# A change to a kernel

A Trainium2 kernel in Tile. Each change is traced through the code before it is run; then its result is given, and at the end why.

## The inputs

From the reference program:

~~~python
D_MODEL = 1024
BATCH = 1
SEQ = 1024
DEPTH = 2
GRID_W = 64
CTX_LEN = 256
D_MIX = D_MODEL
N_GROUPS = 4
GROUP_W = D_MIX // N_GROUPS
NA_HEADS = 4
NA_HEAD_DIM = GROUP_W // NA_HEADS
NA_WIN_R_MAX = 8
NA_WIN_C = 16
POOL_WINDOWS = (2, 4, 8, 16)
POOL_CH = GROUP_W // len(POOL_WINDOWS)
FNO_GROUPS = 4
FNO_CH = GROUP_W // FNO_GROUPS
MLA_HEADS = 4
MLA_NOPE = 64
MLA_ROPE = 32
MLA_V = GROUP_W // MLA_HEADS
MLA_Q_RANK = 256
MLA_KV_RANK = 128
ROPE_BASE = 10000.0
Q_BLOCK = 128
PROJ_SIZES = (GROUP_W, GROUP_W, GROUP_W, GROUP_W, GROUP_W, MLA_Q_RANK, MLA_KV_RANK, MLA_ROPE)
D_IN = 5 * GROUP_W + MLA_Q_RANK + MLA_KV_RANK + MLA_ROPE
N_EXPERTS = 16
EC_CAPACITY_FACTOR = 2
D_EXPERT = 1024
EPS = 1e-6
kernel_name = 'hybrid_diffusion_parallel_head_groups'
~~~

The reference program's inputs, by name, type and shape:

~~~text
x: float32 [1, 1024, 1024]
c: float32 [1, 1024]
ctx: float32 [1, 256, 1024]
c_ctx: float32 [1024]
ada_w: float32 [2, 1024, 6144]
ada_b: float32 [2, 6144]
norm1_g: float32 [2, 1024]
norm2_g: float32 [2, 1024]
w_in: float32 [2, 1024, 1696]
na_bias: float32 [2, 4, 15, 31]
pool_w: float32 [2, 4, 64, 64]
pool_scale: float32 [2, 256]
fno_w: float32 [2, 256, 256]
mla_q_norm: float32 [2, 256]
mla_w_uq: float32 [2, 256, 384]
mla_kv_norm: float32 [2, 128]
mla_w_uk: float32 [2, 128, 256]
mla_w_uv: float32 [2, 128, 256]
grp_norm: float32 [2, 4, 256]
w_out: float32 [2, 1024, 1024]
router_w: float32 [2, 1024, 16]
exp_w_gate: float32 [2, 16, 1024, 1024]
exp_w_up: float32 [2, 16, 1024, 1024]
exp_w_down: float32 [2, 16, 1024, 1024]
final_norm: float32 [1024]
~~~

## The kernel

This version passes the check below. Parts that the changes do not touch are left out, as marked.

~~~python
import itertools
import numpy as np
import concourse.bass as bass
import concourse.tile as tile
from concourse import mybir
from concourse.masks import make_identity
F32 = mybir.dt.float32
F32R = mybir.dt.float32r
I32 = mybir.dt.int32
BF16 = mybir.dt.bfloat16
AF = mybir.ActivationFunctionType
ALU = mybir.AluOpType
# ... lines 13 to 15 left out
D = 1024
# ... lines 17 to 19 left out
KT = 8
H = 4
NE = 16
# ... lines 23 to 26 left out
WIN_C = 16
NEG = -1e30
AHEAD, BEHIND = (4, 12), (3, 4)
GROUPS = (0, 2), (2, 2), (4, 4), (8, 2)
NWP, NHP = 6, 31
SMALL = (16, 28), (64, 6), (256, 8), (512, 6)
# ... lines 33 to 37 left out
def f32(ap):
    return ap.bitcast(F32)
class Line:
    def __init__(self):
        self.now, self.todo = 0, []
    def add(self, gen, delay):
        self.todo.append([self.now + delay, gen])
    def run(self, due):
        for w in [w for w in self.todo if w[0] <= due]:
            d = next(w[1], self)
            if d is self:
# ... lines 49 to 53 left out
        self.run(self.now)
    def drain(self):
        while self.todo:
            self.tick()
class Kernel:
    def __init__(self, nc, tc, a, dbg=None):
        self.nc, self.tc, self.a, self.dbg = nc, tc, a, dbg or {}
        self.pending, self.delays = [[], []], ()
    def wpage(self, shape, dt=F32, name="wp"):
        return self.sb.tile(shape, dt, name=name, tag="wp", bufs=NWP)
    def half(self, shape, dt=F32, name="hp"):
        return self.sb.tile(shape, dt, name=name, tag="hp", bufs=NHP)
    def small(self, shape, dt=F32, name="sm"):
        n = int(np.prod(shape[1:])) // (2 if dt == BF16 else 1)
        size, bufs = next((z, b) for z, b in SMALL if n <= z)
        return self.sb.tile(shape, dt, name=name, tag=f"s{size}", bufs=bufs)
    def b1(self, shape, name="b1"):
        return self.ps.tile(shape, F32, name=name, tag="b1", bufs=8 - NM)
    def m1(self, shape, name="m1"):
        return self.ps.tile(shape, F32, name=name, tag="m1", bufs=NM)
# ... lines 74 to 80 stand in the diff
    def mm(self, out, l, r, start, stop):
        self.nc.tensor.matmul(out, l, r, start=start, stop=stop)
    def mm3(self, out, lh, ll, rh, rl, start, stop):
        self.mm(out, lh, rh, start, False)
        self.mm(out, lh, rl, False, False)
        self.mm(out, ll, rh, False, stop)
    def tr(self, out, src):
        p = src.shape[0]
        self.nc.tensor.transpose(out, src, self.ident[:p, :p])
    def rstd(self, *args):
        for _ in self.rstd_steps(*args):
            pass
    def rstd_steps(self, out, ss, n, width, pool=False):
        nc = self.nc
        v = self.small([128, 16], name="rs_v")[:, :n]
        nc.vector.tensor_scalar(v, ss, 1.0 / width, EPS, op0=ALU.mult, op1=ALU.add)
        r = self.small([128, 16], name="rs_r")[:, :n]
        if pool:
            nc.gpsimd.tensor_tensor(r, v, self.mhalf[:, :n], ALU.pow)
# ... lines 100 to 105 left out
        nc.vector.tensor_tensor(t, r, r, ALU.mult)
        nc.vector.tensor_tensor(t, t, v, ALU.mult)
        nc.vector.tensor_scalar(t, t, -0.5, 1.5, op0=ALU.mult, op1=ALU.add)
        nc.vector.tensor_tensor(out, r, t, ALU.mult)
    def sumsq(self, out, src, width):
        scr = self.scr
        self.nc.scalar.activation(scr[:, :width], src, AF.Square, accum_out=out)
    def brow(self, out, row, width):
        self.nc.sync.dma_start(out, bass.AP(tensor=row.tensor, offset=row.offset, ap=[[0, 128], [1, width]]))
    def setup(self):
# ... lines 116 to 122 left out
        nc.vector.tensor_tensor(self.ident2, self.ident[:, :64], self.ident[:, 64:], ALU.add)
# ... lines 124 to 129 left out
        self.cc = cs.tile([128, KT, 32], F32, name="cc")
        nc.vector.memset(self.cc, 0.0)
        o = DEPTH * V_ROWS
        for r in range(2):
            nc.scalar.activation(self.cc[:, :, r], self.vec[:, o + 8 * r:o + 8 * r + 8], AF.Silu)
    def tables(self):
# ... lines 136 to 142 left out
        self.aff = self.cst.tile([128, NT + NTC, NE], F32, name="aff")
        self.take = self.cst.tile([128, NT + NTC, NE, 5], BF16, name="take")
        rh, rl = [self.small([128, NT + NTC], BF16, name="rowp") for _ in range(2)]
        nc = self.nc
        nc.vector.tensor_copy(rh, rows)
        nc.vector.tensor_tensor(rl, rows, rh, ALU.subtract)
        for j, r in enumerate((rh, rl)):
            nc.vector.tensor_copy(self.take[:, :, :, j], r[:, :, None].to_broadcast([128, NT + NTC, NE]))
# ... lines 151 to 154 left out
        self.before = self.cst.tile([128, 128], BF16, name="before")
        self.nc.vector.tensor_scalar(self.before, self.slots, rows[:, :1], float(-BIG), op0=ALU.subtract, op1=ALU.is_gt)
    def ada(self, i, r, ahead=0):
        nc, a = self.nc, self.a
        p, w = None, {}
        for s in range(KT + ahead):
            if s < KT:
                w[s] = [self.half([128, 1024], name="ada_w") for _ in range(2)]
# ... lines 163 to 165 left out
            k = s - ahead
            if k >= 0:
                if k == 0:
                    p = self.b1([128, 512], name="ada_p")
                for j in range(4):
                    nc.tensor.matmul(p[32 * j:32 * j + 32, :], self.cc[:, k, :],
                                     w[k][j // 2][:, (j % 2) * 512:(j % 2 + 1) * 512],
                                     start=(k == 0), stop=(k == KT - 1), tile_position=(0, 32 * j))
            if s < KT + ahead - 1:
# ... lines 175 to 178 left out
        nc.vector.tensor_tensor(m, p, b, ALU.add)
# ... lines 180 to 185 left out
    def mod_feature(self, i, m):
# ... lines 187 to 194 left out
        for c in range(2):
            nc.vector.tensor_scalar(f[:, c, 1], f[:, c, 1], 1.0, None, op0=ALU.add)
            nc.vector.tensor_tensor(f[:, c, 1], f[:, c, 1], g, ALU.mult)
# ... lines 198 to 207 left out
    def take_x(self, t):
        if t in self.early:
            return self.early.pop(t)
        if t not in self.xs:
            return self.load_x(t)
        nc, x = self.nc, self.xs.pop(t)
        place, yh, yl = self.extra
        for n in range(2):
# ... lines 216 to 219 left out
            nc.vector.tensor_tensor(x[:, s], p, x[:, s], ALU.add)
        return x
    def normed(self, t0, n):
# ... lines 223 to 230 left out
        for t in range(n):
            self.nc.vector.tensor_scalar(xn[t], xn[t], r[:, t:t + 1], None, op0=ALU.mult)
        return xn
    def normed_T(self, xn, k):
        p = self.b1([128, 512], name="xT")[:, :len(xn) * 128]
        for q, x in enumerate(xn):
            self.tr(p[:, q * 128:(q + 1) * 128], x[:, k * 128:(k + 1) * 128])
        return p
    def norm1_start(self):
        n = GROUPS[0][1]
        xn = self.normed(0, n)
        o = [self.half([128, 2, 128 * n], name="xnT") for _ in range(4)]
        for k in range(KT):
# ... lines 244 to 249 left out
    def norm1(self, i, side, start, then):
        nc = self.nc
        f = self.modf[i]
        self.hT = [[self.half([128, 1024], F32R, name=f"hT{k}") for k in range(KT)],
                   [self.wpage([128, 2, 1024], F32R, name=f"hTl{k}") for k in range(4)]]
        self.hTc = [self.wpage([128, 8, 256], F32R, name=f"hTc{j}") for j in range(2)]
        for t0, n in GROUPS:
            c = int(t0 >= NT)
            if t0 == 0 and start:
                src = lambda k: start[k // 2][:, k % 2]
            else:
                src = lambda k, xn=self.normed(t0, n): self.normed_T(xn, k)
            for k in range(KT):
                p = src(k)
# ... lines 264 to 267 left out
                nc.vector.tensor_tensor(lo, y, f32(hi), ALU.subtract)
            if t0 == 0:
                then()
            else:
                next(side, None)
# ... lines 273 to 278 left out
    def proj_latent(self, i):
# ... lines 280 to 282 left out
        def load():
            for k in range(0, KT, 2):
                raw = self.half([128, 2, 416], name="wD")
                nc.sync.dma_start(raw, a["w_in"][i, k * 128:k * 128 + 256, C_QC:C_QC + 416].rearrange(
# ... lines 287 to 289 left out
                self.split(hi, lo, raw)
                w.append((hi, lo))
        def tile(t):
            p = self.m1([128, 416], name="pD")
            for k in range(KT):
                hi, lo = w[k // 2]
                self.mm3(p, self.h(0, k, t * 128, 128), self.h(1, k, t * 128, 128), hi[:, k % 2], lo[:, k % 2],
                         k == 0, k == KT - 1)
# ... lines 298 to 303 left out
    def proj_va(self, i):
# ... lines 305 to 307 left out
        def load():
            for k in range(0, KT, 4):
                raw = self.half([128, 4, 256], name="wr")
                nc.sync.dma_start(raw, self.a["w_in"][i, k * 128:k * 128 + 512, C_VA:C_VA + 256].rearrange(
# ... lines 312 to 314 left out
                self.split(hi, lo, raw)
                w.append((hi, lo))
        def pair(t0):
            self.vA.append(self.half([128, 2, H, 2, 64], F32R, name="vA"))
            for t in (t0, t0 + 1):
                p = self.m1([128, 256], name="pV")
                for k in range(KT):
                    hi, lo = w[k // 4]
                    self.mm3(p, self.h(0, k, t * 128, 128), self.h(1, k, t * 128, 128), hi[:, k % 4], lo[:, k % 4],
                             k == 0, k == KT - 1)
                v = self.vA[-1][:, t % 2]
                self.split(v[:, :, 0], v[:, :, 1], p.rearrange("p (h d) -> p h d", h=H))
        return [(load if t == 0 else None, lambda t=t: pair(t)) for t in range(0, NT + NTC, 2)]
    def proj_feat(self, i, c0, put, putc):
        nc = self.nc
        w = {}
        def load(m):
            raw = self.half([128, 8, 128], name="fr")
            nc.sync.dma_start(raw, self.a["w_in"][i, :, c0 + m * 128:c0 + (m + 1) * 128].rearrange(
# ... lines 334 to 336 left out
            self.split(hi, lo, raw)
            w[m] = hi, lo
        def compute(m):
            hi, lo = w[m]
            p = [self.m1([128, 512], name="pF") for _ in range(2)]
            for k in range(KT):
                for n in range(2):
                    self.mm3(p[n], hi[:, k], lo[:, k], self.h(0, k, n * 512, 512), self.h(1, k, n * 512, 512),
                             k == 0, k == KT - 1)
            for n in range(2):
                put(m, n * 512, p[n])
            if putc is not None:
                p = self.m1([128, 256], name="pFc")
                for k in range(KT):
                    self.mm3(p, hi[:, k], lo[:, k], self.hTc[0][:, k], self.hTc[1][:, k], k == 0, k == KT - 1)
                putc(m, 0, p)
        return [(lambda m=m: load(m), lambda m=m: compute(m)) for m in range(2)]
    def put_q(self, tiles, alloc):
        def put(m, t0, p):
            for h in (2 * m, 2 * m + 1):
# ... lines 357 to 361 left out
                self.nc.vector.scalar_tensor_tensor(q[o], p[r], 0.125, f32(q[r]), op0=ALU.mult, op1=ALU.subtract)
        return put
    def put_k(self, tiles, alloc):
        nc = self.nc
        def put(m, t0, p):
            for h in (2 * m, 2 * m + 1):
# ... lines 368 to 372 left out
                nc.vector.tensor_tensor(lo[r], p[r], f32(hi[r]), ALU.subtract)
# ... lines 374 to 376 left out
    def pool_buf(self, n):
        alloc = self.half if n == L else self.small
        u = alloc([128, n + 16], name="pu")
# ... lines 380 to 382 left out
    def pool_weights(self, i):
# ... lines 384 to 391 left out
        nc.gpsimd.tensor_tensor(w, w, sc.rearrange("p (m f) -> p m f", m=2), ALU.mult)
# ... lines 393 to 426 left out
    def fno_weights(self, i):
# ... lines 428 to 432 left out
        raw = self.half([128, 2, 512], name="fwr")
# ... lines 434 to 438 left out
        hi = self.half([128, 2, 512], F32R, name="fwh")
        lo = self.half([128, 2, 512], F32R, name="fwl")
        self.split(hi, lo, raw)
        return raw, hi, lo
    def fourier(self, i, fl, out):
        nc, a = self.nc, self.a
        raw, wh, wl = self.fw
# ... lines 446 to 516 left out
    def fourier_ctx(self, i, fl, out):
        nc, a = self.nc, self.a
        raw, wh, wl = self.fw
# ... lines 520 to 551 left out
        for _ in self.pt_steps(*args):
# ... lines 553 to 582 left out
        self.nc.vector.tensor_reduce(rs, sums, axis=AX.X, op=ALU.add)
# ... lines 584 to 666 left out
    def bias_tables(self, i, h):
        nc, a = self.nc, self.a
        raw = self.half([128, 16, 64], name="tabr")
        nc.gpsimd.memset(raw, 0.0)
        pad = a["na_pad"]
        src = bass.AP(tensor=pad.tensor, offset=pad.offset + (i * H + h) * 15 * 128, ap=[[1, 64], [128, 15], [1, 64]])
        nc.sync.dma_start(raw[0:64, 0:15], src)
        nc.sync.dma_start(raw[64:128, 1:16], src)
        for _ in range(4):
# ... lines 676 to 785 left out
    def mla_prep(self, i, ctx_q):
        nc, a = self.nc, self.a
        vo = i * V_ROWS
        raw = self.half([128, 2, 384], name="uq")
# ... lines 790 to 793 left out
        raw = self.half([128, 512], name="ukv")
# ... lines 795 to 801 left out
        for t0 in range(0, NT + NTC, 2):
            c = t0 == NT
            do_q = ctx_q or not c
            src, kr = self.tokD[t0 // 2]
            src = [src[:, t] for t in range(2)]
            if not c:
                self.rope(kr.rearrange("p t (h d) -> p t h d", h=1), 1, t0, 2)
            rows = [self.half([128, 1024], name="qkvr") for _ in range(2)]
            ss = self.small([128, 2, 2], name="ssD")
            for t in range(2):
                if do_q:
                    self.sumsq(ss[:, 0, t:t + 1], src[t][:, :256], 256)
                self.sumsq(ss[:, 1, t:t + 1], src[t][:, 256:], 128)
# ... lines 815 to 818 left out
            for t in range(2):
                if do_q:
                    nc.vector.tensor_scalar(src[t][:, :256], src[t][:, :256], rs[:, 0, t:t + 1], None, op0=ALU.mult)
                nc.vector.tensor_scalar(src[t][:, 256:], src[t][:, 256:], rs[:, 1, t:t + 1], None, op0=ALU.mult)
            lq = self.half([128, 2, 2, 256], F32R, name="lTq") if do_q else None
            lk = self.small([128, 2, 256], F32R, name="lTkv")
            for kk in range(0 if do_q else 2, 3):
                p = self.b1([128, 256], name="lT")
                for t in range(2):
                    self.tr(p[:, t * 128:(t + 1) * 128], src[t][:, kk * 128:(kk + 1) * 128])
                o = vo + (V_QN + kk if kk < 2 else V_KN)
                hi, lo = (lq[:, 0, kk], lq[:, 1, kk]) if kk < 2 else (lk[:, 0], lk[:, 1])
                self.split(hi, lo, p, self.vec[:, o:o + 1])
            for t in range(2):
                cs = slice(t * 128, (t + 1) * 128)
                row = rows[t]
                if do_q:
                    p = self.b1([128, 384], name="qp")
                    for kk in range(2):
                        self.mm3(p, lq[:, 0, kk, cs], lq[:, 1, kk, cs], wqh[:, kk], wql[:, kk], kk == 0, kk == 1)
# ... lines 839 to 850 left out
    def head_T(self, hi, lo, src, c0, scale=None):
        n = src.shape[1]
        p = self.b1([128, 512], name="hT4")
        for t in range(n):
            self.tr(p[:96, t * 128:(t + 1) * 128], src[:, t, c0:c0 + 96])
        self.split(hi[:96], lo[:96], p[:96, :n * 128], scale)
# ... lines 857 to 866 left out
    def heads(self, h):
        self.qT[h] = [self.half([128, 1024], F32R, name=f"qT{h}") for _ in range(2)]
        self.kT[h] = [self.half([128, 1024], F32R, name=f"kT{h}") for _ in range(2)]
        q, k = self.pair
        for j in range(2):
            cols = slice(512 * j, 512 * j + 512)
            for dst, src, scale in ((self.kT[h], k[j], None), (self.qT[h], q[j], MLA_SCALE)):
                self.head_T(dst[0][:, cols], dst[1][:, cols], src, 96 * (h % 2), scale)
                yield
    def prep_d(self, i, ctx_q):
# ... lines 877 to 892 left out
        yield from self.heads(0)
        self.vD = [self.half([128, 2, H, 2, 64], F32R, name=f"vD{j}") for j in range(5)]
        hd = lambda x: x.rearrange("p t (h d) -> p t h d", h=H)
        for j in (4, 0, 1, 2, 3):
            v = self.small([128, 2, 256], name="vr")
            nc.sync.dma_start(v, self.rows(2 * j, 2, 768, 1024))
            for t in range(2):
                s = hd(v)[:, t]
                self.split(self.vD[j][:, t, :, 0], self.vD[j][:, t, :, 1], s, lo_on=nc.gpsimd)
# ... lines 902 to 908 left out
    def units_d(self, i, out):
        nc, k = self.nc, self
        class Unit:
            delays = (0, 1)
            def __init__(u, h, g, q, first):
                u.h, u.g, u.q = h, g, q
                u.first = first or u
            def scores(u):
# ... lines 917 to 922 left out
                for j, (n, rh, rl) in enumerate([(512, kh[:96, c:c + 512], kl[:96, c:c + 512]) for c in (0, 512)]
# ... lines 924 to 926 left out
                    nc.vector.tensor_reduce(mx[:, j:j + 1], u.S[j], axis=AX.X, op=ALU.max)
# ... lines 928 to 930 left out
                nc.vector.tensor_reduce(u.nm, mx, axis=AX.X, op=ALU.max, negate=True)
                yield
            def exps(u):
                if u.q == 0:
                    u.sums = k.small([128, 2, 3], name="smA")
                sm = u.first.sums[:, u.q]
                u.P = k.half([128, 1024], name="PA")
                u.Pc = k.small([128, 256], name="Pc")
                for j, P in enumerate((u.P[:, :512], u.P[:, 512:], u.Pc)):
                    nc.scalar.activation(P, u.S[j], AF.Exp, bias=u.nm, accum_out=sm[:, j:j + 1])
                    yield
            def turn(u):
                if u.q == 0:
                    u.pth, u.ptl = k.wpage([128, 8, 256], F32R, name="pth"), k.wpage([128, 8, 256], F32R, name="ptl")
                    u.pch = k.small([128, 2, 256], F32R, name="pch")
                    u.pcl = k.small([128, 2, 256], F32R, name="pcl")
                f = u.first
                qq = slice(u.q * 128, (u.q + 1) * 128)
                yield from k.pt_steps(f.pth[:, :, qq], f.ptl[:, :, qq], u.P, 8)
                yield from k.pt_steps(f.pch[:, :, qq], f.pcl[:, :, qq], u.Pc, 2)
# ... lines 951 to 972 left out
    def load_wout(self, i, ahead=1):
        self.wo = []
        raw = {}
        for s in range(KT + ahead):
            if s < KT:
                raw[s] = self.half([128, 1024], name="wor")
                self.nc.sync.dma_start(raw[s], self.a["w_out"][i, s * 128:(s + 1) * 128, :])
            k = s - ahead
            if k >= 0:
                hi = self.half([128, 1024], F32R, name="woh")
                lo = self.half([128, 1024], F32R, name="wol")
                self.split(hi, lo, raw.pop(k), lo_on=self.nc.gpsimd)
                self.wo.append((hi, lo))
            yield
    def prep(self, i, P, d=None):
        nc = self.nc
        ct = self.wpage([128, 2, 1024], name="ct")
        w = 768 if d else 1024
        nc.sync.dma_start(ct[:, :, :w], self.cat[2 * P * 128:(2 * P + 2) * 128, :w].rearrange("(t p) f -> p t f", p=128))
        if d:
            for _ in range(4):
# ... lines 994 to 997 left out
        src = [[ct[:, t, g * 256:(g + 1) * 256] for g in range(4)] for t in range(2)]
        for t in range(2):
            for g in range(w // 256):
                self.sumsq(ss[:, t, g:g + 1], src[t][g], 256)
                yield
        if d:
            o = next(iter(d.values()))
            for t in range(2):
                src[t][3] = o[:, t]
                self.sumsq(ss[:, t, 3:], src[t][3], 256)
# ... lines 1008 to 1010 left out
        for _ in self.rstd_steps(rs.rearrange("p a b -> p (a b)"), ss.rearrange("p a b -> p (a b)"), 8, 256, True):
            yield 4
        for t in range(2):
            for g in range(4):
                v = ct[:, t, g * 256:(g + 1) * 256]
                if d:
                    nc.vector.tensor_scalar(v, src[t][g], rs[:, t, g:g + 1], None, op0=ALU.mult)
# ... lines 1018 to 1023 left out
        hi, lo = [[self.half([128, 4, 256], F32R, name="cT") for _ in range(2)] for _ in range(2)]
# ... lines 1025 to 1028 left out
        for k in range(-1, KT // 2 + 1):
            if k + 1 < KT // 2:
# ... lines 1031 to 1034 left out
            for q in range(2 * k, 2 * k + 2) if 0 <= k < KT // 2 else ():
                nc.scalar.activation(hi[q // 4][:, q % 4], p[k][:, q % 2], AF.Copy, scale=gain(q))
            for q in range(2 * k - 2, 2 * k) if k >= 1 else ():
                nc.vector.scalar_tensor_tensor(lo[q // 4][:, q % 4], p[k - 1][:, q % 2], gain(q), f32(hi[q // 4][:, q % 4]),
                                               op0=ALU.mult, op1=ALU.subtract)
            yield
        self.cT[P] = hi, lo
        for t in range(2):
            x = self.wpage([128, 2, 1024], name="xm")
            nc.sync.dma_start(x[:, 0], self.tile_of(self.xin, 2 * P + t))
            self.xm[2 * P + t] = x
    def vectors(self, i, c):
# ... lines 1047 to 1055 left out
        nc.vector.scalar_tensor_tensor(a2, a2, 1.0, g2, op0=ALU.add, op1=ALU.mult)
        yield
    def merge(self, i, with_ctx):
        nc, a = self.nc, self.a
        self.slot = self.small([128, NT, NE], name="slot")
        self.slot_c = self.small([128, NTC, NE], name="slotc") if with_ctx else None
        rw = self.small([128, KT, 32], name="rw")
        nc.gpsimd.memset(rw, 0.0)
        nc.sync.dma_start(rw[:, :, :16], a["router_w"][i].rearrange("(k p) e -> p k e", p=128))
        def mix(t, h2T):
            p = [self.m1([128, 512], name="mixp") for _ in range(2)]
# ... lines 1067 to 1069 left out
            for m in range(2):
                ws = slice(m * 512, (m + 1) * 512)
                for k in range(KT):
                    self.mm3(p[m], ch[k // 4][:, k % 4, c], cl[k // 4][:, k % 4, c], self.wo[k][0][:, ws], self.wo[k][1][:, ws],
                             k == 0, k == KT - 1)
                    line.tick()
                line.add(residual(t, p, m, ss, h2T), 1)
        def residual(t, p, m, ss, h2T):
# ... lines 1078 to 1080 left out
            nc.vector.tensor_tensor(mg[:, s], p[m], gt1[:, s], ALU.mult)
            nc.vector.tensor_tensor(x[:, s], x[:, s], mg[:, s], ALU.add)
# ... lines 1083 to 1089 left out
            nc.vector.tensor_tensor(s2, ss[:, :1], ss[:, 1:], ALU.add)
            for _ in self.rstd_steps(r2, s2, 1, 1024, True):
# ... lines 1092 to 1099 left out
                nc.scalar.activation(h2T[:, 4 * j:4 * j + 4, q], tp[j], AF.Copy)
            for j in range(2):
                s = slice(j * 512, (j + 1) * 512)
                nc.vector.scalar_tensor_tensor(mg[:, s], x[:, s], r2, a2[:, s], op0=ALU.mult, op1=ALU.mult)
                late = t >= 2 * n - 2
                (nc.vector if late else nc.gpsimd).tensor_tensor(mg[:, s], mg[:, s], b2[:, s], ALU.add)
                yield 2 if late or not j else 3
            nc.sync.dma_start(self.tile_of(self.hrow, t), mg)
            turn(0)
            yield
            put(0)
            yield
            turn(1)
            yield
            put(1)
            yield
            if t % 2:
                yield from self.router(rw, h2T, t - 1)
                yield
# ... lines 1119 to 1125 stand in the diff
        with self.tc.manual_schedule(engines={E.PE, E.DVE, E.Activation}):
            for P in range(n):
                if P + 1 < n:
                    line.add(self.prep(i, P + 1), 0)
                    if P + 1 == 4:
                        line.run(line.now)
                        line.add(self.vectors(i, 1), 0)
                        line.run(line.now)
                h2T = self.wpage([128, 8, 256], name="h2T")
                for t in (2 * P, 2 * P + 1):
                    mix(t, h2T)
        if i + 1 < DEPTH:
            line.add((2 for _ in self.ada(i + 1, 0, ahead=2)), 0)
        line.drain()
    def router(self, rw, h2T, t0):
        nc = self.nc
        p = self.b1([128, 256], name="lg")
        for k in range(KT):
            s = 32 * (k % 4)
            nc.tensor.matmul(p[s:s + 32], rw[:, k], h2T[:, k], start=(k < 4), stop=(k >= 4), tile_position=(0, s))
# ... lines 1146 to 1154 left out
        nc.vector.tensor_reduce(mx, lg, axis=AX.X, op=ALU.max)
        e = self.small([128, 2, 16], name="lex")
        nc.vector.tensor_tensor(e, lg, mx[:, :, None].to_broadcast([128, 2, 16]), ALU.subtract)
# ... lines 1158 to 1160 left out
        nc.vector.tensor_reduce(mx, e, axis=AX.X, op=ALU.add)
        nc.vector.reciprocal(mx, mx)
        aff = self.aff[:, t0:t0 + 2]
        nc.vector.tensor_tensor(aff, e, mx[:, :, None].to_broadcast([128, 2, 16]), ALU.mult)
# ... lines 1165 to 1167 left out
        nc.gpsimd.tensor_tensor(rest, aff, g[0], ALU.subtract)
        nc.gpsimd.tensor_copy(g[1], rest)
        nc.gpsimd.tensor_tensor(g[2], rest, g[1], ALU.subtract)
    def lists(self, t0, n, cap):
        nc = self.nc
        full = cap == 128
        w = 64 if full else 128
        r, c = 16 * n * 128 // w, min(w, cap)
        p = self.b1([128, w], name="afT")[:r]
        for j in range(r // 32):
            u, h = j % (n // 2), j // (n // 2)
            nc.tensor.matmul(p[32 * j:32 * j + 32], self.aff[:, t0 + 2 * u:t0 + 2 * u + 2].rearrange("p t e -> p (t e)"),
                             self.ident[:, w * h:w * h + w], start=True, stop=True, tile_position=(0, 32 * j))
        cur, spare = [self.small([128, w], name="tks")[:r] for _ in range(2)]
        nc.vector.tensor_copy(cur, p)
        vals = self.small([128, c], name="tkv")[:r]
        for q in range(c // 8):
            s = slice(8 * q, 8 * q + 8)
            nc.vector.max(out=vals[:, s], in_=cur)
            if q + 1 < c // 8:
                nc.vector.match_replace(out=spare, in_to_replace=vals[:, s], in_values=cur, imm_value=-1.0)
            cur, spare = spare, cur
            yield
        if full:
            vals = yield from self.join(vals[:r // 2], vals, True)
        return vals
# ... lines 1194 to 1198 left out
    def join(self, x, y, full=False):
# ... lines 1200 to 1205 left out
        m, o = [self.small([128, 128], name="tkm")[:n, :2 * w if full else w] for _ in range(2)]
# ... lines 1207 to 1210 left out
        while d:
# ... lines 1212 to 1218 left out
    def best_four(self):
        self.best = None
        v = yield from self.lists(0, 4, CAP)
        v = yield from self.join(v[:32], v)
        self.best = yield from self.join(v[:16], v)
    def best_six(self):
        v = yield from self.lists(4, 2, CAP)
        v = yield from self.join(v[:16], v)
        while self.best is None:
            yield
        v = yield from self.join(self.best, v)
        self.best = v, v
    def best_all(self):
        v = yield from self.lists(6, 2, CAP)
        v = yield from self.join(v[:16], v)
        while type(self.best) is not tuple:
            yield
        yield from self.assign(0, NT, self.best[0], v, CAP)
        self.first = self.columns(0)
    def best_ctx(self):
        v = yield from self.lists(NT, NTC, CAPC)
        yield from self.assign(NT, NTC, v[:16], self.second(v), CAPC)
    def assign(self, t0, nt, x, y, cap):
# ... lines 1242 to 1245 left out
        nc.vector.tensor_reduce(least, m, axis=AX.X, op=ALU.min)
        d = self.small([16, 16], name="chd")
        nc.vector.tensor_scalar(d, self.ident[:16, :16], least, None, op0=ALU.mult)
# ... lines 1249 to 1257 left out
        with nc.allow_low_precision("counts up to 8"):
            nc.vector.tensor_reduce(above[:, 0], x[:, :, :16].rearrange("p t e -> p e t"), axis=AX.X, op=ALU.add)
# ... lines 1260 to 1267 left out
        nc.vector.scalar_tensor_tensor(v, pos, float(-BIG), x[:, :nt], op0=ALU.add, op1=ALU.mult)
        slot = self.slot_c if t0 else self.slot
        nc.vector.tensor_tensor(slot, v[:, :, :16], v[:, :, 16:], ALU.add)
        yield
    def columns(self, e, ctx=False):
        nc = self.nc
        t0, nt = (NT, NTC) if ctx else (0, NT)
        s = (self.slot_c if ctx else self.slot)[:, :, e:e + 1]
        hot = self.small([128, nt, 128], BF16, name="hot")
        if ctx:
            nc.vector.tensor_tensor(hot.rearrange("p t (j c) -> p t j c", c=32),
                                    s[:, :, :, None].to_broadcast([128, nt, 4, 32]),
                                    self.slots[:, None, None, :32].to_broadcast([128, nt, 4, 32]), ALU.is_equal)
        else:
            nc.vector.tensor_tensor(hot, s.to_broadcast([128, nt, 128]), self.slots[:, None, :].to_broadcast([128, nt, 128]),
                                    ALU.is_equal)
        p = self.b1([128, 5], name="tkp")
        for t in range(nt):
            self.mm(p, hot[:, t], self.take[:, t0 + t, e], t == 0, t == nt - 1)
        ii = self.small([128, 1], I32, name="tkii")
        if ctx:
            row = self.small([128, 1], name="tkfc")
            nc.vector.tensor_reduce(row, p[:, :2], axis=AX.X, op=ALU.add)
            nc.vector.tensor_tensor(ii, row, self.quarter, ALU.add)
        else:
            with nc.allow_low_precision("a row's number"):
                nc.vector.tensor_reduce(ii, p[:, :2], axis=AX.X, op=ALU.add)
            if e == NE - 1:
                self.place_of = self.small([128, 1], name="tkfc")
                nc.vector.tensor_copy(self.place_of, ii)
        g = self.small([128, 1], name="tkg")
        nc.vector.tensor_reduce(g, p[:, 2:], axis=AX.X, op=ALU.add)
        return ii, g
    def moe(self, i, with_ctx):
        nc, a = self.nc, self.a
        last = i == DEPTH - 1
        def weights():
            order = []
            for e in range(NE + 1):
                if e < NE:
# ... lines 1308 to 1321 stand in the diff
            nc.gpsimd.indirect_dma_start(out=xg, out_offset=None, in_=self.hrow[0],
                                         in_offset=bass.IndirectOffsetOnAxis(ap=idl, axis=0))
            return xg
        stream = weights()
# ... lines 1326 to 1356 stand in the diff
            for k in range(KT):
                hi, lo, raw = ready.pop(0)
                late.append((k, raw))
                for n in range(2):
# ... lines 1361 to 1408 stand in the diff
                    s = slice(n * 512, (n + 1) * 512)
                    self.split(yh[:, s], yl[:, s], y[:, s])
                self.extra = place, yh, yl
# ... lines 1412 to 1422 stand in the diff
                q = self.small([128, 256], name="gt2q")
                row = self.mods[i][1, 5 * D:6 * D]
                nc.sync.dma_start(q, bass.AP(tensor=row.tensor, offset=row.offset, ap=[[256, 4], [0, 32], [1, 256]]))
# ... lines 1426 to 1434 stand in the diff
            prep_x(cur)
        for e in range(NE):
            nxt = gather(e + 1) if e + 1 < NE else None
            if e == NE - 3:
                rows = self.half([128, 1024], name="iota")
                self.brow(rows, a["k_iota"][0], 1024)
# ... lines 1441 to 1446 stand in the diff
                gt2, gt2q = gates()
            if prev is not None:
                down(e - 1, prev)
            prep_h(cur)
            prev, cur = cur, nxt
        ready += stream
        if not last:
            self.latent = self.proj_latent(i + 1)
            self.latent[0][0]()
# ... lines 1456 to 1466 stand in the diff
        nc, a = self.nc, self.a
        fn = self.half([128, 1024], name="fn")
        self.brow(fn, a["final_norm"], 1024)
        tiles = {}
        for t0 in range(0, NT + 2, 2):
            if t0 < NT:
                ss = self.small([128, 2], name="ss1")
                tiles[t0] = ss, [self.take_x(t0 + t) for t in range(2)]
                for t in range(2):
                    self.sumsq(ss[:, t:t + 1], tiles[t0][1][t], 1024)
            if t0:
                ss, xs = tiles.pop(t0 - 2)
                r = self.small([128, 2], name="rs1")
                self.rstd(r, ss, 2, 1024, True)
                for t, x in enumerate(xs):
                    if t == 0:
                        nc.vector.scalar_tensor_tensor(x, x, r[:, :1], fn, op0=ALU.mult, op1=ALU.mult)
                    else:
                        nc.scalar.activation(x, x, AF.Copy, scale=r[:, 1:])
                        nc.gpsimd.tensor_tensor(x, x, fn, ALU.mult)
# ... lines 1487 to 1490 left out
    def layer(self, i, stop=None):
# ... lines 1492 to 1494 left out
        self.xacc, self.hrow = [[self.dr.tile([n, D], F32, name=f"{nm}{i}{n}") for n in ((L,) if last else (L, LC))]
                                for nm in ("xacc", "hrow")]
        self.cat = self.dr.tile([rows, D], F32, name=f"cat{i}")
# ... lines 1498 to 1504 left out
        def keep_heads(g, t0, n, one=False):
            o = {}
            per = 8 if one else min(n, 4)
            def put(h, t):
                j = t // per
                if j not in o:
                    o[j] = (self.wpage if one else self.half if n > 2 else self.small)([128, per, 256], name="oh")
# ... lines 1512 to 1521 left out
        if i == 0:
            start = self.norm1_start()
            ada = self.ada(0, 0)
            next(ada)
            chunks[0][0]()
            for _ in ada:
                pass
# ... lines 1529 to 1531 left out
        ada = (x for r in (1, 2) for x in self.ada(i, r, ahead=2))
        self.norm1(i, ada, start, lambda: None)
        cp = nc.scalar.activation
        fl, pu, puc = {}, {}, {}
# ... lines 1536 to 1540 left out
        def put_pl(m, t0, p):
            if t0 == 0:
                pu[m] = self.pool_buf(L)
            cp(pu[m][:, 8 + t0:8 + t0 + 512], p, AF.Copy)
# ... lines 1545 to 1565 left out
        def four():
            self.fw = self.fno_weights(i)
            yield
            yield from self.fourier(i, fl, keep(2, 0))
# ... lines 1570 to 1572 left out
        def pool():
            pw = self.pool_weights(i)
            yield
            yield from self.pool_mix(pw, [pu[0], pu[1]], L, keep(1, 0))
            if not last:
                yield from self.pool_mix(pw, [puc[0], puc[1]], LC, keep(1, NT))
# ... lines 1579 to 1581 left out
        for n, (_, compute) in enumerate(chunks):
# ... lines 1583 to 1585 left out
            next(ada, None)
            if n in side:
                next(side[n], None)
        for g in (ada, mla, fo, po):
            for _ in g:
                pass
        self.qA, self.kA, self.kAc = qa, ka, kac
        self.mixers(i, last, keep_heads, qac)
        for g, nm in enumerate("abcd"):
# ... lines 1595 to 1606 left out
    def mixers(self, i, last, keep_heads, qc):
        self.tabs = {}
        units = []
        def add(make, put_done):
# ... lines 1611 to 1616 left out
        if not last:
            add(lambda put: self.ctx_units(lambda h: (qc[h],) * 2, lambda h: self.kAc[h],
                                           lambda h: [self.vA[4][:, c, h] for c in range(2)], put),
                keep_heads(0, NT, NTC))
        a0 = add(lambda put: self.units_a(i, put), keep_heads(0, 0, NT))
        d0 = len(units)
        if not last:
# ... lines 1624 to 1629 left out
            add(lambda put: self.ctx_units(q, k, lambda h: [self.vD[4][:, c, h] for c in range(2)], put),
                keep_heads(3, NT, NTC))
        keep_d = keep_heads(3, 0, NT, True)
        d1 = add(lambda put: self.units_d(i, put), keep_d)
        for _ in self.bias_tables(i, 0):
            pass
# ... lines 1636 to 1641 left out
        late = [(d1 + 8 * h - 6, self.heads(h)) for h in range(1, H)]
        self.cT, self.xm, self.vecs = {}, {}, {}
        def vectors():
            self.own = self.vectors(i, 0)
            next(self.own)
            yield
        side += [(d1 + 18, self.load_wout(i)), (d1 + 33, vectors()), (d1 + 22, self.prep(i, 0, keep_d[0].tiles))]
        def steps(side):
            s = 0
            live = []
            while s < len(units) + 5 or live:
                live += [g for t, g in side if max(t, 0) == s]
                for g in list(live):
                    if next(g, self) is self:
# ... lines 1656 to 1658 left out
        self.pipeline(units, steps(side), steps(late))
    def run(self, stop=None):
        tc = self.tc
        with tc.tile_pool(name="cst", bufs=1) as self.cst, tc.tile_pool(name="sb", bufs=1) as self.sb, \
                tc.tile_pool(name="ps", bufs=1, space=bass.MemoryType.PSUM) as self.ps, \
                tc.tile_pool(name="dr", bufs=1, space=bass.MemoryType.DRAM) as self.dr:
            self.modf = {}
            self.mods = [self.dr.tile([2, 6 * D], F32, name=f"mods{i}") for i in range(DEPTH)]
# ... lines 1667 to 1670 left out
            for i in range(DEPTH):
                self.layer(i, stop if stop and stop[1] is None else (stop[0] if stop and stop[1] == i else None))
# ... lines 1673 to 1675 left out
def constants():
# ... lines 1677 to 1684 left out
    st = np.clip(q - WIN_C // 2, 0, 64 - WIN_C)
    m = np.where((kc >= st) & (kc < st + WIN_C), 0.0, NEG)
# ... lines 1687 to 1692 left out
    for g, w in enumerate((2, 4, 8, 16)):
# ... lines 1694 to 1708 left out
    for s, f in enumerate((np.cos, np.sin)):
# ... lines 1710 to 1712 left out
    def parts(x):
# ... lines 1714 to 1716 left out
        hi = u.astype(np.uint32).view(np.float32)
# ... lines 1718 to 1720 left out
    k["k_dft"] = np.stack([parts(np.cos(an) / 256), parts(np.sin(an) / 256)], 1)
    h = np.arange(256)
    an = 2 * np.pi * ((h[:, None] * h[None]) % 256) / 256
    k["k_dftc"] = parts(np.concatenate([np.cos(an) / 128, -np.sin(an) / 128]))
    return {n: np.ascontiguousarray(v, np.float32) for n, v in k.items()}
def arrays_of(inputs):
    f = {n: np.ascontiguousarray(v) for n, v in inputs.items()}
    pad = np.zeros((DEPTH, H, 15, 128), np.float32)
    pad[:, :, :, 48:79] = f.pop("na_bias")[:, :, :, ::-1]
    f["na_pad"] = pad
    f["x"] = np.concatenate([f["x"][0], f.pop("ctx")[0]])
# ... lines 1732 to 1743 left out
def kernel(**inputs):
    import concourse.bacc as bacc
    from concourse.bass_utils import run_bass_kernel_spmd
# ... lines 1747 to 1749 left out
    aps["out"] = nc.dram_tensor("out", (L, D), F32, kind="ExternalOutput").ap()
# ... lines 1751 to 1753 left out
    return r.results[0]["out"].reshape(1, L, D)
~~~

## The check

Each version is built for the chip and then run in the instruction-level simulator with its race detector on. The run must end, and the outputs must be finite and agree with the reference within bounds. A version can fail by a data race, a semaphore race, a deadlock, NaN or inf, wrong values, a read of memory that it has not written, or a refusal by the build. The simulator fills memory that was never written with NaN and refuses most reads of bytes that still belong to an earlier tile. Tile gives a tile its slot at its first write; tiles of one tag take their slots in the order in which the code first writes them, while other ready work may be reordered; a deadlock over slots is found when the kernel is built. The race detector takes semaphore waits and drains, with what follows from them, as order. Queue order serves between TensorE's matmuls and transposes, except in the row-tile case below; on another engine it does not order a compute instruction's write after an earlier compute instruction's read, whatever the distance. It also counts as data races, when nothing orders them, two engines on one PSUM bank and 32-partition quadrant, reads included; two matmuls from different row tiles of one tiling mode into one bank and quadrant; and two Pool instructions in which different Q7 cores both read or both write the same 16 partitions, the cores being counted from each operand's start partition. A wait on an engine's compute instruction covers its earlier compute instructions. Most reads of SBUF or PSUM bytes last written under another tensor's name are refused, padding included.

## Change 1, to the kernel above

~~~diff
--- before.py
+++ after.py
@@ -74,7 +74,7 @@
     def split(self, hi, lo, src, scale=None, lo_on=None):
         if scale is None:
             self.nc.scalar.activation(hi, src, AF.Copy)
-            (lo_on or self.nc.vector).tensor_tensor(lo, src, f32(hi), ALU.subtract)
+            self.parted = (lo_on or self.nc.vector).tensor_tensor(lo, src, f32(hi), ALU.subtract)
         else:
             self.nc.scalar.activation(hi, src, AF.Copy, scale=scale)
             self.nc.vector.scalar_tensor_tensor(lo, src, scale, f32(hi), op0=ALU.mult, op1=ALU.subtract)
@@ -1119,7 +1119,7 @@
                 if t // 2 in then:
                     yield from then[t // 2]()
         n = 5 if with_ctx else 4
-        then = {1: self.best_four, 2: self.best_six, 3: self.best_all, 4: self.best_ctx}
+        then = {1: self.best_four, 2: self.best_six, 3: self.best_all}
         line = Line()
         line.add(self.own, 6)
         E = mybir.EngineType
@@ -1308,14 +1308,21 @@
                     order += [a["exp_w_gate"][i, e], a["exp_w_up"][i, e]]
                 if e:
                     order.append(a["exp_w_down"][i, e - 1])
-            for n, w in enumerate(order):
-                for k2 in range(4):
-                    raw = self.wpage([128, 2, 1024], name="ewr")
-                    nc.sync.dma_start(raw, w[k2 * 256:(k2 + 1) * 256, :].rearrange("(k p) f -> p k f", p=128))
+            parts = [(w[r:r + 256, :], n < NE * 3) for n, w in enumerate(order) for r in range(0, D, 256)]
+            if with_ctx:
+                first = [(w[r:r + 256, :], False) for w in (order[0], order[1], order[4]) for r in range(0, D, 256)]
+                end = parts[-4 - 2 * len(first):]
+                parts[-len(end):] = [x for n, z in enumerate(first) for x in (end[2 * n], end[2 * n + 1], z)] + end[-4:]
+            for n, (w, parted) in enumerate(parts):
+                raw = self.wpage([128, 2, 1024], name="ewr")
+                nc.sync.dma_start(raw, w.rearrange("(k p) f -> p k f", p=128))
+                if not parted:
+                    yield None, None, raw
+                else:
                     for kk in range(2):
                         hi = self.half([128, 1024], F32R, name="ewh")
                         lo = self.half([128, 1024], F32R, name="ewl")
-                        self.split(hi, lo, raw[:, kk], lo_on=nc.gpsimd if n * KT + 2 * k2 + kk < AHEAD[i] else None)
+                        self.split(hi, lo, raw[:, kk], lo_on=nc.gpsimd if 2 * n + kk < AHEAD[i] else None)
                         yield hi, lo, raw[:, kk]
         def gather_tokens(idl):
             xg = self.half([128, 1024], name="xg")
@@ -1326,31 +1333,65 @@
         ready = [next(stream) for _ in range(AHEAD[i] - BEHIND[i])]
         xg0 = gather_tokens(self.first[0])
         ready += [next(stream) for _ in range(BEHIND[i])]
-        takes = {}
+        takes, takes_c = {}, {}
         def take(e):
             if e < NE:
-                takes[e] = (self.columns(e) if e else self.first), self.columns(e, True) if with_ctx else (None, None)
+                takes[e] = self.columns(e) if e else self.first
+                if with_ctx and e > 1:
+                    takes_c[e] = self.columns(e, True)
         take(0)
         if with_ctx:
             hq, xq = [v[1].rearrange("r (j f) -> (r j) f", j=4) for v in (self.hrow, self.xacc)]
         def gather(e):
-            st = {}
-            (idl, st["gate"]), (idc, st["gate_c"]) = takes.pop(e)
-            st["to"] = idl, idc
-            st["xg"] = gather_tokens(idl) if e else xg0
-            if with_ctx:
-                xc = self.small([128, 256], name="xgc")
-                nc.gpsimd.indirect_dma_start(out=xc, out_offset=None, in_=hq,
-                                             in_offset=bass.IndirectOffsetOnAxis(ap=idc, axis=0))
-                st["xc"] = xc
+            st = {"to": takes.pop(e)}
+            st["xg"] = gather_tokens(st["to"][0]) if e else xg0
             return st
+        def gather_ctx(e, st):
+            st["toc"] = takes_c.pop(e) if e in takes_c else self.columns(e, True)
+            st["xc"] = self.small([128, 512] if e == 0 else [128, 256], name="xgc")[:, :256]
+            nc.gpsimd.indirect_dma_start(out=st["xc"], out_offset=None, in_=hq,
+                                         in_offset=bass.IndirectOffsetOnAxis(ap=st["toc"][0], axis=0))
         def prep_x(st):
             sh, sl = [self.half([128, 8, 128], F32R, name="xs") for _ in range(2)]
             self.pt_split(sh, sl, st["xg"], 8)
             st["x"] = (sh, sl)
-            if with_ctx:
+            if "xc" in st:
                 st["c"] = self.ctxT(st["xc"])
-        def gemm(xT, xc, pc, ahead=True):
+        def shares(pc, xc, k, raw):
+            for j in range(4):
+                nc.tensor.matmul(pc[32 * j:32 * j + 32, :], xc[:, k % 2, k // 2], raw[:, j * 256:(j + 1) * 256],
+                                 start=(k == 0), stop=(k == KT - 1), tile_position=(0, 32 * j))
+        def first_ctx():
+            raw = yield
+            st = first
+            st["c"] = self.ctxT(st["xc"], 512)
+            cx = self.b1([128, 2, 256], name="cx0")
+            for m in range(2):
+                for k in range(0, KT, 2):
+                    for kk in range(2):
+                        shares(cx[:, m], st["c"], k + kk, raw[:, kk])
+                    if m and k == KT - 2:
+                        ctx_inner(st, cx, 512)
+                    raw = yield
+            xc = self.ctxT(st["gc"], 512)
+            cx = self.b1([128, 256], name="cx0")
+            for k in range(0, KT, 2):
+                for kk in range(2):
+                    shares(cx, xc, k + kk, raw[:, kk])
+                if k == KT - 2:
+                    ctx_out(st, cx, 512)
+                raw = yield
+        def ctx_inner(st, cx, size=256):
+            gc = st["gc"] = self.small([128, size], name="egc")[:, :256]
+            nc.scalar.activation(gc, cx[:, 0], AF.Silu)
+            nc.vector.tensor_tensor(gc, cx[:, 1], gc, ALU.mult)
+        def ctx_out(st, cx, size=256):
+            idc, gate = st["toc"]
+            yc = self.small([128, size], name="eyc")[:, :256]
+            nc.vector.scalar_tensor_tensor(yc, cx, gate, gt2q, op0=ALU.mult, op1=ALU.mult)
+            nc.gpsimd.indirect_dma_start(out=xq, out_offset=bass.IndirectOffsetOnAxis(ap=idc, axis=0),
+                                         in_=yc, in_offset=None, compute_op=ALU.add)
+        def gemm(xT, xc, pc, ahead=True, beside=None):
             p = [self.m1([128, 512], name="moeP") for _ in range(2)]
             sh, sl = xT
             late = []
@@ -1361,48 +1402,54 @@
                     s = slice(n * 512, (n + 1) * 512)
                     self.mm3(p[n], sh[:, k], sl[:, k], hi[:, s], lo[:, s], k == 0, k == KT - 1)
                 if xc is not None and len(late) == 4:
-                    for kk, r in late:
-                        for j in range(4):
-                            nc.tensor.matmul(pc[32 * j:32 * j + 32, :], xc[:, kk % 2, kk // 2],
-                                             r[:, j * 256:(j + 1) * 256], start=(kk == 0), stop=(kk == KT - 1),
-                                             tile_position=(0, 32 * j))
+                    for late_k in late:
+                        shares(pc, xc, *late_k)
                     late = []
-                if ahead or len(ready) < KT - 1 - k:
+                if beside:
+                    next(beside, None)
+                if ahead or len(ready) < KT - (0 if with_ctx else 1) - k:
                     ready.extend(itertools.islice(stream, 1))
+                while ready and ready[0][0] is None:
+                    share0.send(ready.pop(0)[2])
+                    if ahead:
+                        ready.extend(itertools.islice(stream, 1))
             return p
         def gate_up(e, st, nxt):
-            cx = self.b1([128, 2, 256], name="cx") if with_ctx else None
             xc = st.get("c")
-            pg = gemm(st["x"], xc, cx[:, 0] if with_ctx else None)
+            cx = self.b1([128, 2, 256], name="cx") if xc is not None else [None] * 2
+            cg, cu = (cx[:, 0], cx[:, 1]) if xc is not None else cx
+            pg = gemm(st["x"], xc, cg, beside=ctx_lists if e == 0 else None)
             g = self.half([128, 1024], name="eg")
             for n in range(2):
                 nc.scalar.activation(g[:, n * 512:(n + 1) * 512], pg[n], AF.Silu)
-            if nxt is not None:
+            if nxt is not None and (e or not with_ctx):
                 prep_x(nxt)
-            pu = gemm(st["x"], xc, cx[:, 1] if with_ctx else None)
+            if e == 0 and with_ctx:
+                for _ in ctx_lists:
+                    pass
+                gather_ctx(1, nxt)
+                prep_x(nxt)
+            pu = gemm(st["x"], xc, cu)
             for n in range(2):
                 s = slice(n * 512, (n + 1) * 512)
                 nc.vector.tensor_tensor(g[:, s], pu[n], g[:, s], ALU.mult)
             st["g"] = g
-            if with_ctx:
-                gc = self.small([128, 256], name="egc")
-                nc.scalar.activation(gc, cx[:, 0], AF.Silu)
-                nc.vector.tensor_tensor(gc, cx[:, 1], gc, ALU.mult)
-                st["gc"] = gc
+            if xc is not None:
+                ctx_inner(st, cx)
         def prep_h(st):
             hh, hl = [self.half([128, 8, 128], F32R, name="ehs") for _ in range(2)]
             self.pt_split(hh, hl, st["g"], 8)
             st["h"] = (hh, hl)
-            if with_ctx:
+            if "gc" in st:
                 st["hc"] = self.ctxT(st["gc"])
         def down(e, st):
-            cx = self.b1([128, 256], name="cx") if with_ctx else None
+            cx = self.b1([128, 256], name="cx") if "hc" in st else None
             p = gemm(st["h"], st.get("hc"), cx, e != NE - 2)
             y = self.half([128, 1024], name="ey")
-            idl, idc = st["to"]
+            idl, gate = st["to"][:2]
             for n in range(2):
                 s = slice(n * 512, (n + 1) * 512)
-                nc.vector.scalar_tensor_tensor(y[:, s], p[n], st["gate"], gt2[:, s], op0=ALU.mult, op1=ALU.mult)
+                nc.vector.scalar_tensor_tensor(y[:, s], p[n], gate, gt2[:, s], op0=ALU.mult, op1=ALU.mult)
             if e == NE - 1:
                 yh, yl = [self.half([128, 1024], F32R, name="eyp") for _ in range(2)]
                 for n in range(2):
@@ -1412,11 +1459,8 @@
             if e < NE - 1 or not last:
                 nc.gpsimd.indirect_dma_start(out=self.xacc[0], in_=y, in_offset=None, compute_op=ALU.add,
                                              out_offset=bass.IndirectOffsetOnAxis(ap=idl, axis=0))
-            if with_ctx:
-                yc = self.small([128, 256], name="eyc")
-                nc.vector.scalar_tensor_tensor(yc, cx, st["gate_c"], gt2q, op0=ALU.mult, op1=ALU.mult)
-                nc.gpsimd.indirect_dma_start(out=xq, out_offset=bass.IndirectOffsetOnAxis(ap=idc, axis=0),
-                                             in_=yc, in_offset=None, compute_op=ALU.add)
+            if cx is not None:
+                ctx_out(st, cx)
         def gates():
             g, q = self.half([128, 1024], name="gt2"), None
             if with_ctx:
@@ -1426,9 +1470,20 @@
             self.mod_row(g, i, 5, 0)
             return g, q
         cur, prev = gather(0), None
+        ctx_lists, share0 = None, first_ctx()
+        next(share0)
         if with_ctx:
+            first = cur
             prep_x(cur)
             take(1)
+            def lists(behind):
+                steps = self.best_ctx()
+                with self.tc.issue_after(behind):
+                    for _ in steps:
+                        break
+                yield
+                yield from steps
+            ctx_lists = lists(self.parted.ins)
         else:
             gt2, gt2q = gates()
             take(1)
@@ -1441,6 +1496,11 @@
             if e == NE - 2:
                 place = self.half([128, 1024], F32R, name="place")
                 nc.vector.tensor_scalar(place, rows, self.place_of, None, op0=ALU.is_equal)
+            if with_ctx and e:
+                if e + 1 < NE:
+                    gather_ctx(e + 1, nxt)
+                if e == NE - 3:
+                    gather_ctx(0, first)
             take(e + 2)
             gate_up(e, cur, nxt)
             if with_ctx and e == 0:
@@ -1456,11 +1516,11 @@
         self.xin = self.xacc
         self.xs = {t: self.load_x(t) for t in range(NT)}
         down(NE - 1, prev)
-    def ctxT(self, x):
+    def ctxT(self, x, size=256):
         p = self.b1([128, 2, 128], name="cxT")
         for s in range(2):
             self.tr(p[:, s], x[:, s * 128:(s + 1) * 128])
-        o = self.small([128, 2, 4, 32], name="cxo")
+        o = self.small([128, size], name="cxo")[:, :256].rearrange("p (s j t) -> p s j t", s=2, j=4)
         self.nc.vector.tensor_copy(o.rearrange("p s j t -> p s (j t)"), p)
         return o
     def final(self):
~~~

### Trace

1. The diff, hunk by hunk.
 - `split`: keeps the last subtract instruction in `self.parted`. No operand changes.
 - `merge`: `then` loses entry 4, so `best_ctx` no longer runs there.
 - `weights`: a flat list `parts` of 256-row pieces. With context, 12 repeat pieces of expert 0 are interleaved near the end. Tags "wp" and "hp".
 - `take`, `gather`, `gather_ctx`: the context index columns go into `takes_c`. New shape [128,512] for "xgc" at e = 0.
 - `prep_x`, `shares`, `first_ctx`, `ctx_inner`, `ctx_out`: expert 0's context share moves to the end of the layer. b1 tiles "cx0", small tiles of 512.
 - `gemm`: new `beside`, a new `ready` threshold, and a loop that sends unsplit pieces to `share0`.
 - `gate_up`, `prep_h`, `down`: context parts become conditional on `"c"`, `"gc"`, `"hc"`. `best_ctx` is stepped beside gate_up(0).
 - set-up and loop: `ctx_lists`, `share0`, and calls of `gather_ctx`.
 - `ctxT`: a size argument.

2. `parts`. `order` has 48 matrices: gate0, up0, gate1, up1, down0, and so on, so `order[4]` is down0. Four pieces each give 192, and `n < NE * 3` is 48, so all of these are split. The offload test was `n * KT + 2 * k2 + kk`; now `2 * n + kk` with n counting pieces, 8 per matrix as before. `end` holds 28 pieces, the last seven matrices: gate14, up14, down13, gate15, up15, down14, down15. The first 24 take one repeat piece after every two; the last 4 follow plain. 24/2 = 12 repeats, which equals `len(first)`.

3. Can `gemm` pop a `None` triple as weights? In layer 0, `ready` holds 4. A middle trip with a repeat z: [d0 d1 d2 d3]; after k=3 the list is [z d4 d5 d6]; the `while` sends z and refills. In down(14), `ahead` is False:
 - k=0: 3 < 8, adds z10. k=1: 3 < 7, adds d4. k=2: 3 < 6, adds d5. k=3: 3 < 5, adds d6, then z10 is sent with no refill, leaving [d4 d5 d6].
 - k=4: 2 < 4, adds d7. k=5: 2 < 3, adds z11. k=6: 2 < 2 is false. k=7: 1 < 1 is false, and z11 is sent.
 The list ends empty, and `ready += stream` brings the 8 entries of down15. No `None` is popped as weights.

4. Does `first_ctx` run off its end? `next(share0)` stops at the first `raw = yield`. Sends 1 to 4 are m=0, 5 to 8 are m=1 with `ctx_inner` on the eighth, and 9 to 12 are the down product with `ctx_out` on the twelfth, after which it yields again. Twelve sends match twelve pieces, with no StopIteration. In layer 1 nothing is sent.

5. Slots of "wp" (`NWP` = 6). The worst trip has late pieces k0 to k2 (two raws), z, the raw of k4/k5 and the new raw of k6: five raws, with the `late` readers emitted before the next refill at k=3. This closes.

6. Who writes the context slots before `columns(e, True)` reads them? The only printed writer is `assign`, through `slot = self.slot_c if t0 else self.slot` and `nc.vector.tensor_tensor(slot, v[:, :, :16], v[:, :, 16:], ALU.add)`. With t0 = NT it is reached from `best_ctx` alone. `merge` still makes the tile, `self.slot_c = self.small([128, NT...` in its NTC form, but `then` now ends at 3, so nothing in `merge`'s printed lines writes it. The write has moved into `ctx_lists = lists(self.parted.ins)`, a generator that has executed nothing at that line.

7. When does the generator first advance? `pg = gemm(st["x"], xc, cg, beside=ctx_lists if e == 0 else None)` calls `next(beside, None)` after every k, from the first on, and `for _ in ctx_lists` would finish any rest between the gate and up products. Both are inside `gate_up(0, ...)`, so `slot_c` is complete only in the middle of `gate_up(0)`.

8. Now the reads, in code order for layer 0:
 - `take(0)`: `if with_ctx and e > 1` is false. No context read.
 - `take(1)`: false again.
 - loop e = 0: `gather(1)` uses `takes.pop(1)` only. `if with_ctx and e:` is false.
 - then `take(e + 2)` is `take(2)`. Here `e > 1` is true, so `takes_c[e] = self.columns(e, True)` runs.
 - only then `gate_up(e, cur, nxt)`.
 Is `columns` a generator that could be deferred? It contains no `yield` and ends in `return ii, g`, so its instructions are traced at once.

9. What `columns(2, True)` reads: `s = (self.slot_c if ctx else self.slot)[:, :, e:e + 1]`, then a VectorE `tensor_tensor(hot..., s[:, :, :, None].to_broadcast([128, nt, 4, 32]), ..., ALU.is_equal)`. The operand is column 2 of `slot_c`, and no earlier traced instruction wrote it. Could Tile place the later write first? Its dependencies follow traced accesses, so the later `assign` becomes a write after this read, not a producer. The tile has not had its first write, hence no slot of its own filled with data. The read therefore meets memory that was never written, or bytes of an earlier tile of that tag (32 floats, tag s64). This is a fault on every schedule.

10. Could the threshold be harmless because e = 2's value goes unused? `gather_ctx(2, nxt)` at loop e = 1 does `takes_c.pop(e) if e in takes_c`, so the early columns are used: `st["toc"][0]` drives an indirect gather from `hq` and later a scatter-add. For e = 3, `take(3)` comes at loop e = 1, after `gate_up(0)`, which is sound. Expert 1 and expert 0 compute their columns late, also sound. Only expert 2 is early.

11. Remaining places. `gather_ctx(0, first)` is at e = 13, before the first repeat piece is sent in gate_up(14), so `xc` exists. `"gc"` appears in `first` long after prep_h(0), so down(0) has `cx` None. In gate_up(0), `cx = [None] * 2` is only unpacked. In `shares`, each row tile spans all of K and only the column position 32*j changes, so the writes land in separate quadrants. `ctxT` with size 512 slices 256 columns and views them as 2 x 4 x 32, whole and written in full. Both cx0 groups of 256 floats share one 2 KiB bank in sequence: m=0 ends before m=1 starts. The Trainium skill's PSUM page says that a `first_mm` clears bits, not data, so the first result stays readable.

12. Weighing. The stream order, the repeat count and the PSUM sharing close. The certain fault is the read of `slot_c` by `columns(2, True)` at loop e = 0, traced before `best_ctx` has produced it. It is in layer 0 and comes ahead of any wrong gather that it would cause. The forecast is a refused read of memory not written; a build-time complaint about the unplaced tile is the lesser possibility.

Verdict before the run: it reads memory that it has not written, or goes out of bounds (chance of passing: 4 in 100).

### Result

The version read memory that it had not written, or went out of bounds.

~~~text
RuntimeError: Attempt to read data for sbuf tensor slotc_7353 (id: 1065) accessed memory that's potentially conflicting with
  - lex_8935 (line 69, 
~~~

## Trying a fix

Steps 8 and 9 found it: `take(2)` reads `slotc_7353` before `assign` writes it. The message's `lex_8935`, made in `small` at line 69, is the router's 32-float tile of the same tag s64. Expert 2's columns must follow `best_ctx`; `gather_ctx` already has that path.

~~~diff
--- before.py
+++ after.py
@@ -1338,5 +1338,5 @@
             if e < NE:
                 takes[e] = self.columns(e) if e else self.first
-                if with_ctx and e > 1:
+                if with_ctx and e > 2:
                     takes_c[e] = self.columns(e, True)
         take(0)
~~~

Expert 2's context columns are now computed by `gather_ctx(2, nxt)` at loop e = 1, after `gate_up(0)` has exhausted `ctx_lists`; the first early ones, expert 3's, follow in that same trip. No tile is added, and the values stay the same. What remains: slots of the small tags during `best_ctx`, the `issue_after` edge, and the repeated pieces at the layer's end. Their printed order closes, so passing is likely. Chance of passing: 80 in 100.

The patched version passed the check.

The patched version passed in the simulator and was not run on a chip. The patch cures the fault: `columns(2, True)` is now traced after `ctx_lists` is exhausted. It gives up only the early computation of expert 2's context columns, which now comes in `gather_ctx(2, nxt)` in trip 1. Experts 3 to 15 keep theirs, and no other printed place needs mending. The pass covers the small tags, the `issue_after` edge and the repeated pieces together; no run tested any of them alone.

## Why change 1 failed

The rule that decides the case comes from the check as described: most reads of SBUF or PSUM bytes last written under another tensor's name are refused. Before the change, `best_ctx` ran in `merge`, ahead of `moe`, so every context read found its slots written.

A chip would be harmed too (not run): expert 2's gather and scatter-add use those columns, so the router's stale values would stand in for slots.

The trace in hindsight. The forecast was right. Steps 8 and 9 decided it, and step 9 had named the tag s64. The recounts hold: 192 pieces, 28 in `end`, 12 repeats and 12 sends, and an empty `ready` after down(14). The result settles step 12's remaining doubt: the read was refused over another tile's bytes, with no build complaint about an unplaced tile. Step 10 is borne out by the patched version, which moves expert 2 alone.

To carry over. When a producer is moved into a generator stepped later, list every read of its tile and compare each one's place in the traced order with the place where the generator writes it. The trip alone does not decide: here `take(2)` and the end of the generator are both in trip 0, and the call comes before `gate_up(0)`.
